# A change to a kernel

A Trainium2 kernel in Tile. Each change is traced through the code before it is run; then its result is given, and at the end why.

## The inputs

From the reference program:

~~~python
D_MODEL = 1024
BATCH = 1
SEQ = 256
DEPTH = 2
N_A_LAYERS = DEPTH // 2
N_B_LAYERS = DEPTH - N_A_LAYERS
POOL_WINDOWS = (2, 4, 8, 16)
N_POOL_GROUPS = len(POOL_WINDOWS)
POOL_GROUP = D_MODEL // N_POOL_GROUPS
HEAD_DIM = 128
N_HEADS = D_MODEL // HEAD_DIM
MOBA_BLOCK = 256
MOBA_TOPK = 3
Q_CHUNK = 64
D_FF = ((8 * D_MODEL // 3 + 255) // 256) * 256
ROPE_THETA = 10000.0
EPS = 1e-6
N_SUBLAYERS = 3
N_MOD = 3 * N_SUBLAYERS
MACARON_WEIGHT = 0.5
DEPTH_2 = 1
CHUNK = 64
Q_BLOCK = 128
SSM_WIDTH = 1024
SSM_GROUP = 16
SSM_GROUPS = SSM_WIDTH // SSM_GROUP
SSM_STATE = 64
DT_MIN = 1e-3
DT_MAX = 1e-1
MLA_HEADS = 16
QK_NOPE = 64
QK_ROPE = 32
V_HEAD = 64
Q_LORA = 256
KV_LORA = 256
MLA_WIDTH = MLA_HEADS * V_HEAD
ROPE_BASE = 10000.0
IN_SPLITS = (SSM_WIDTH, SSM_WIDTH, Q_LORA, KV_LORA, QK_ROPE, MLA_WIDTH, D_MODEL, D_MODEL)
IN_WIDTH = sum(IN_SPLITS)
_drawn_inputs = setup_inputs
def setup_inputs(seed=0):
    out = dict(first_inputs(seed))
    for name, value in second_inputs(seed + 1).items():
        if name != "x":
            out[name + "_2"] = value
    return out
def setup_inputs(seed=0):
    import zlib
    import numpy as np
    out = dict(_drawn_inputs(seed))
    spreads = {}
    factors = {'kv_norm': 5.585,
     'k_norm': 8.0,
     'q_norm': 8.0,
     'b_ada_2': 5.838,
     'g_pre_2': 8.0,
     'ssm_log_dt_2': 31.88,
     'ssm_a_re_2': 64.0,
     'ssm_a_im_2': 24.328,
     'ssm_b_re_2': 36.48,
     'ssm_b_im_2': 36.208,
     'ssm_c_re_2': 35.024,
     'ssm_c_im_2': 37.456,
     'b_glu_2': 64.0,
     'g_q_norm_2': 8.0,
     'g_kv_norm_2': 8.0,
     'g_post_2': 64.0}
    for name, (base, spread) in spreads.items():
        noise = np.random.default_rng([zlib.crc32(name.encode()), seed]).standard_normal(out[name].shape)
        drawn = base * np.exp(spread * noise) if base else spread * noise
        out[name] = __import__('jax').numpy.asarray(drawn.astype(out[name].dtype))
    for name, factor in factors.items():
        out[name] = (out[name] * factor).astype(out[name].dtype)
    return out
~~~

## The kernel

This version passes the check below. Parts that the changes do not touch are left out, as marked.

~~~python
from collections import deque
from contextlib import ExitStack
import numpy as np
import concourse.bass as bass
import concourse.tile as tile
from concourse import mybir
F32 = mybir.dt.float32
F32R = mybir.dt.float32r
BF = mybir.dt.bfloat16
I32 = mybir.dt.int32
AF = mybir.ActivationFunctionType
OP = mybir.AluOpType
PSUM = bass.MemoryType.PSUM
D = 1024
T = 256
KB = 8
FF = 2816
FB = 22
# ... lines 19 to 24 stand in the diff
def lead(l, f):
    return 3 if (l, f) == (0, 0) else 2
def _tiles_a(w, order=None):
    k, n = w.shape
    return w.reshape(k // 128, 128, n // 128, 128).transpose(2, 0, 1, 3)
def _pack(blocks):
    b = blocks.reshape(-1, 8, 128, 128)
    return np.ascontiguousarray(b.transpose(0, 2, 1, 3)).reshape(-1, 128, 1024)
def _pack_a(w):
    return _pack(_tiles_a(w).reshape(-1, 128, 128))
def _pack_b(w, width):
    k, n = w.shape
    t = w.reshape(k // 128, 128, n // width, width // 128, 128).transpose(2, 0, 3, 1, 4)
    return _pack(t.reshape(-1, 128, 128))
def _cols(v):
    return np.asarray(v).reshape(-1, 128).T
NADA = 184
ADA_PAIR = [m * 8 + k for k in range(8) for m in (0, 1)]
# ... lines 43 to 51 stand in the diff
def prepare(I):
    I = {k: np.asarray(v) for k, v in I.items()}
    A = {}
    A["xT"] = np.ascontiguousarray(I["x"][0].T.reshape(8, 128, T).transpose(1, 0, 2))
    A["c1"] = I["c"].reshape(1, D)
    A["c2"] = I["c_2"].reshape(1, D)
    rows, bias = [], []
    for l in range(2):
        wt = np.ascontiguousarray(I["ada_w"][l].T).reshape(72, 128, D)
        bt = I["ada_b"][l].reshape(72, 128)
        rows.append(wt[ADA_LAYER])
        bias.append(bt[ADA_LAYER])
        if l == 0:
            rows.append(np.ascontiguousarray(I["kv_ada_w"].T).reshape(16, 128, D))
            bias.append(I["kv_ada_b"].reshape(16, 128))
    rows.append(np.ascontiguousarray(I["w_ada_2"][0].T).reshape(24, 128, D))
    bias.append(I["b_ada_2"][0].reshape(24, 128))
    rows = np.concatenate(rows, 0).reshape(NADA, 128, D)
    A["ada"] = np.stack([np.ascontiguousarray(rows[j].reshape(128, 8, 128).transpose(2, 1, 0)).reshape(128, D)
                         if j in ON_PE else rows[j] for j in ADA_SEQ], 0)
    A["cc"] = np.ascontiguousarray(np.stack([_cols(I["c"][0]), _cols(I["c_2"][0])], 1))
    A["adab"] = np.ascontiguousarray(np.concatenate(bias, 0).T)
    A["cols"] = np.ascontiguousarray(np.concatenate(
        [_cols(I["norm_g"]), _cols(I["kv_norm"]), _cols(I["g_pre_2"]), _cols(I["g_post_2"]),
         _cols(I["pool_scale"]), _cols(I["b_glu_2"]), _cols(I["g_q_norm_2"]), _cols(I["g_kv_norm_2"])], 1))
    for l in range(2):
        for f in range(2):
            w = I["ffn_w_in"][l, f].reshape(8, 128, 2, FB, 128).transpose(3, 0, 2, 1, 4)
            n = lead(l, f)
            A[f"win{l}{f}"] = _pack(np.concatenate(
                [w[:n].transpose(1, 0, 2, 3, 4).reshape(-1, 128, 128), w[n:].reshape(-1, 128, 128)], 0))
            A[f"wout{l}{f}"] = _pack_a(I["ffn_w_out"][l, f])
    pw = I["pool_w"][0].reshape(4, 2, 128, 2, 128).transpose(0, 1, 3, 2, 4)
    A["wpool"] = _pack(np.ascontiguousarray(pw).reshape(-1, 128, 128))
    A["wkv"] = _pack_b(I["w_kv"], 512)
    A["wq"] = _pack_b(I["w_q"][0], 512)
    A["wo"] = _pack_a(I["w_o"][0])
    A["kqg"] = np.concatenate([I["k_norm"].reshape(1, 128), I["q_norm"].reshape(1, 128)], 1)
# ... lines 90 to 107 left out
    A["w2"] = np.concatenate(
# ... lines 109 to 113 left out
    A["pos"] = I["positions_2"].reshape(1, T)
# ... lines 115 to 120 left out
    A["ssv"] = np.ascontiguousarray(np.stack(
# ... lines 122 to 124 left out
    A["ssbc"] = np.ascontiguousarray(bc.reshape(128, 4, 16, 2, 16).transpose(2, 0, 1, 3, 4))
    dsk = I["ssm_d_2"][0].reshape(16, 4, 16).transpose(1, 2, 0)
    A["ssd"] = np.ascontiguousarray(np.concatenate([dsk, dsk], 1)).reshape(128, 16)
    f = np.float32
    A["k_ident"] = np.eye(128, dtype=f)
    q, k = np.arange(128)[:, None], np.arange(128)[None]
    A["k_mask"] = np.stack([np.where(k <= q, 0, -1e30), np.where(k // 64 <= q // 64, 0, -1e30)], 1).astype(f)
    A["k_fold"] = (((q - k) % 32 == 0) & (q >= 64) & (k >= 64)).astype(f)
# ... lines 133 to 136 left out
    A["k_rope"] = np.stack([np.concatenate([cs, cs], 1), np.concatenate([sn, -sn], 1)], 0).astype(f) \
# ... lines 138 to 141 left out
    A["k_freq"] = np.stack([inv2[r], sg], 1).astype(f)
    pm = np.zeros((128, 4, 384), f)
    for gi, w in enumerate((2, 4, 8, 16)):
# ... lines 145 to 150 left out
    A["k_pool"] = pm
    A["k_eye16"] = (np.arange(128)[:, None] % 16 == np.arange(16)[None]).astype(f)
    return A
def flat(ap):
    return ap.rearrange("p a b -> p (a b)")
class Stream:
    def __init__(self, nc, raw, hl, sched, depth, ahead):
        self.nc, self.raw, self.hl, self.sched = nc, raw, hl, sched
        self.depth, self.ahead = depth, ahead
        self.tiles, self.split_t = {}, {}
        self.nd = self.ns = self.nh = 0
    def dma(self, upto):
        while self.nd < min(upto, len(self.sched)):
            src, i = self.sched[self.nd]
            t = self.raw.tile([128, 8, 128], F32, name="wraw")
            self.nc.sync.dma_start(flat(t), src[i])
            self.tiles[self.nd] = t
            self.nd += 1
    def split(self, upto):
        while self.ns < min(upto, len(self.sched)):
            self.dma(self.ns + 1)
            raw = self.tiles.pop(self.ns)
            hi = self.hl.tile([128, 8, 128], F32R, name="whi")
            lo = self.hl.tile([128, 8, 128], F32R, name="wlo")
            self.nc.scalar.copy(hi, raw)
            self.nc.vector.tensor_sub(lo, raw, hi.bitcast(F32))
            self.split_t[self.ns] = (hi, lo)
            self.ns += 1
            self.dma(self.ns + self.depth)
    def next(self, hold=False):
        if not hold:
            self.split(self.nh + self.ahead)
        r = self.split_t.pop(self.nh)
        self.nh += 1
        if self.nh >= 6 and self.ahead < HLB - 1:
            self.ahead += 1
            self.depth = RAWB
        return r
class Kernel:
    def __init__(self, nc, tc, h, ctx, dbg=None):
        self.nc, self.tc, self.h, self.ctx = nc, tc, h, ctx
        self.dbg = dbg or {}
        self.bg = deque()
# ... lines 194 to 199 stand in the diff
    def pool(self, name, bufs=1, **kw):
        return self.ctx.enter_context(self.tc.tile_pool(name=name, bufs=bufs, **kw))
    def ps(self, tag):
        return self.psum.tile([128, 512], F32, name="ps" + tag, tag="ps" + tag)
    def plan(self, items, halves, skip=0):
        self.drain()
        self.bg.extend(items)
        self.rate = len(items) / max(1, halves)
        self.credit = -self.rate * skip
    def tick(self):
        self.credit += self.rate
        while self.bg and self.credit >= 1.0:
            self.credit -= 1.0
            self.bg.popleft()()
    def drain(self):
        while self.bg:
            self.bg.popleft()()
        if self.last >= 0 and self.last + 1 < NADA and ADA_SEQ[self.last + 1] in ON_PE:
            for x in range(1, 4):
# ... lines 219 to 236 stand in the diff
        mm(out, hi[:, b], ah, start=first, stop=False)
        mm(out, lo[:, b], ah, start=False, stop=False)
        mm(out, hi[:, b], al, start=False, stop=last)
    def mm3b(self, out, ah, al, whi, wlo, first, last):
        mm = self.nc.tensor.matmul
        mm(out, ah, whi, start=first, stop=False)
        mm(out, ah, wlo, start=False, stop=False)
        mm(out, al, whi, start=False, stop=last)
    def gemv_dma(self, i):
        if i < NADA and i not in self.graw:
            t = self.gpool.tile([128, D], F32, name="graw")
            self.nc.sync.dma_start(t, self.h["ada"][i])
# ... lines 249 to 255 stand in the diff
        if j >= 160 and not self.c2_in:
            self.c2_in = True
            self.nc.sync.dma_start(self.cb, self.h["c2"].to_broadcast([128, D]))
        junk = self.jpool.tile([128, D], BF, name="junk")
# ... lines 260 to 275 stand in the diff
            for i in range(n):
                nc.scalar.copy(self.grow[32 * i:32 * i + 1], ps[32 * i:32 * i + 1, :128])
            self.defer(fin3)
        def fin3():
            nc.tensor.transpose(ps[:, 256:384], self.grow, self.ident)
            nc.vector.tensor_copy(self.modc[:, js[0]:js[0] + n], ps[:, 256:256 + 32 * n:32])
            self.done.update(js)
        return mm, fin, fin3
    def gemvs(self, a, b):
        return [lambda j=j: self.gemv(j) for j in range(a, b) if j not in ON_PE]
    def need(self, a):
        for j in range(*a.indices(NADA)):
            while j not in self.done:
                self.bg.popleft()()
    def mod_ap(self, l, m):
        base = {0: 0, 1: 88, "kv": 72, "p2": 160}[l]
        if l in (0, 1) and m < 2:
            return slice(base + m, base + 16, 2)
        return slice(base + 8 * m, base + 8 * m + 8)
    def gains(self, l, ms, mc, gcol):
        V = self.nc.vector
        g = self.small.tile([128, 2, 8], F32, name="gain")
        a = self.mod_ap(l, mc)
        self.need(a)
        self.need(self.mod_ap(l, ms))
        V.scalar_tensor_tensor(g[:, 0], self.modc[:, a], 1.0, self.adab[:, a], op0=OP.add, op1=OP.add)
        V.scalar_tensor_tensor(g[:, 0], self.cols[:, gcol:gcol + 8], 32.0, g[:, 0], op0=OP.mult, op1=OP.mult)
        a = self.mod_ap(l, ms)
        V.tensor_add(g[:, 1], self.modc[:, a], self.adab[:, a])
# ... lines 305 to 311 stand in the diff
        if w is not None:
            V.tensor_scalar_mul(g, g, w)
        return g
    def st_begin(self, n):
        self.st_n, self.st_i = n, 0
        self.st_acc = [self.tmp.tile([128, T], F32, name="stacc", bufs=1)]
        self.st_last = self.tmp.tile([128, T], F32, name="stlast", bufs=1)
    def st_add(self, src, eng=None, late=None):
        nc = self.nc
        i, n = self.st_i, self.st_n
        self.st_i += 1
        if i == n - 1:
            nc.scalar.activation(self.st_last, src, AF.Square)
        elif i == 0:
            nc.scalar.activation(self.st_acc[0], src, AF.Square)
        elif late is not None and len(self.st_acc) == 1:
            self.st_acc.append(self.tmp.tile([128, T], F32, name="rbs", bufs=1))
            nc.scalar.activation(self.st_acc[1], src, AF.Square)
        else:
            sq = self.tmp.tile([128, T], F32, name="stsq", bufs=2)
            nc.scalar.activation(sq, src, AF.Square)
            acc = self.st_acc[late is not None]
            if late is not None:
                late.append(lambda: nc.vector.tensor_add(acc, acc, sq))
            else:
                (eng or nc.gpsimd).tensor_add(acc, acc, sq)
    def st_half(self, dim, gap=None):
        nc = self.nc
        self.gap = self.gemv_pe(gap) if gap else None
        if gap:
            self.gap[0](0, 3)
        self.st_ps = self.ps("C")
        n = len(self.st_acc) + 1
        for i, acc in enumerate(self.st_acc):
# ... lines 346 to 349 left out
    def st_finish(self):
        nc = self.nc
        ps = self.st_ps
        m = self.small.tile([128, 2], F32, name="stm")
# ... lines 354 to 357 left out
        nc.vector.reduce_sum(m, ps[:, 0:2 * n].rearrange("p (a b) -> p a b", a=2), axis=mybir.AxisListType.X)
        nc.vector.tensor_scalar_add(m, m, self.st_dim * EPS)
        r = self.small.tile([128, 2], F32, name="strs")
        nc.gpsimd.tensor_tensor(r, m, self.mhalf[:, 0:2], op=OP.pow)
        if self.gap:
            self.gap[0](3, 6)
            self.more()
        for th in range(2):
            nc.tensor.transpose(ps[:, 256 + th * 128:256 + (th + 1) * 128],
                                r[:, th:th + 1].to_broadcast([128, 128]), self.ident)
        if self.gap:
            self.gap[0](6, 8)
        return ps[:, 256:]
    def mod_a(self, rb, g, hi, kb):
        nc = self.nc
        hr = self.tmp.tile([128, T], F32, name="hraw", bufs=2)
        nc.vector.scalar_tensor_tensor(hr, self.X[:, kb], g[:, 0, kb:kb + 1], rb, op0=OP.mult, op1=OP.mult)
        nc.scalar.activation(hi[:, kb], hr, AF.Identity, bias=g[:, 1, kb:kb + 1])
        return hr
    def mod_b(self, hr, g, hi, lo, kb):
        self.nc.vector.scalar_tensor_tensor(lo[:, kb], hr, g[:, 1, kb:kb + 1], hi[:, kb].bitcast(F32),
                                            op0=OP.add, op1=OP.subtract)
    def modulated(self, rb, g, hi, lo):
        prev = None
        for kb in range(KB):
            hr = self.mod_a(rb, g, hi, kb)
            if kb == 2 and self.gap:
                self.gap[1]()
                self.gap = None
            if prev:
                self.mod_b(*prev)
            prev = (hr, g, hi, lo, kb)
        self.mod_b(*prev)
    def newh(self):
        hi = self.hpool.tile([128, KB, T], F32R, name="hhi")
        lo = self.hpool.tile([128, KB, T], F32R, name="hlo")
        return hi, lo
    def update(self, kb, ps, g, eng=None, late=None):
        self.nc.vector.scalar_tensor_tensor(self.X[:, kb], ps, g[:, kb:kb + 1], self.X[:, kb],
                                            op0=OP.mult, op1=OP.add)
        self.st_add(self.X[:, kb], eng, late)
    def ffn(self, hh, hl, gate_fn, n0, gap, pre, feed=None):
        nc = self.nc
        with self.tc.tile_pool(name="ffn", bufs=1) as fp:
            shi = fp.tile([128, FB, T], F32R, name="shi")
            slo = fp.tile([128, FB, T], F32R, name="slo")
            def act(i, pg, pu):
                sg = self.tmp.tile([128, T], F32, name="sg", bufs=2)
                nc.scalar.activation(sg, pg[:, :T], AF.Silu)
# ... lines 407 to 413 stand in the diff
            for k in range(KB):
                if feed:
                    feed(k)
                for i in range(n0):
                    for x in range(2):
                        if b % 8 == 0:
                            hi, lo = self.next()
                        self.mm3(pp[i][x][:, :T], hi, lo, b % 8, hh[:, k], hl[:, k], k == 0, k == 7)
                        b += 1
# ... lines 423 to 436 stand in the diff
            for n in range(KB):
                if n == KB - 2:
                    self.drain()
                p = self.ps("AB"[n % 2])
                for k in range(FB):
                    b = n * FB + k
                    if b % 8 == 0:
                        hi, lo = self.next(b >= 168)
                    self.mm3(p[:, :T], hi, lo, b % 8, shi[:, k], slo[:, k], k == 0, k == FB - 1)
                self.defer(self.update, n, p[:, :T], g)
            self.pre = pre()
            self.flush()
            self.st_half(D, gap)
    def proj_a(self, ah, al, evac, kb=KB, tiles=8, tags="AB", T_=T):
        hi = lo = None
        for n in range(tiles):
            p = self.ps(tags[n % len(tags)])
            for k in range(kb):
                b = n * kb + k
                if b % 8 == 0:
                    hi, lo = self.next()
                self.mm3(p[:, :T_], hi, lo, b % 8, ah[:, k], al[:, k], k == 0, k == kb - 1)
            evac(n, p[:, :T_])
    def pool_mixer(self, hh, hl, gate_fn, pre):
        nc = self.nc
        with self.tc.tile_pool(name="poolm", bufs=1) as pp:
            pm = pp.tile([128, 4, 384], F32, name="pm")
            nc.gpsimd.dma_start(pm, self.h["k_pool"])
            z = pp.tile([128, 2, D], F32, name="pz")
            for pr in range(2):
                hi, lo = self.next(True)
                for g2 in range(2):
                    gi = 2 * pr + g2
                    p = self.ps("AB"[g2])
                    for th in range(2):
                        for k in range(2):
                            kb = 2 * gi + k
                            w = (g2 * 2 + k) * 2
                            t = slice(th * 128, th * 128 + 128)
                            self.mm3b(p[:, th * 256:(th + 1) * 256], hh[:, kb, t], hl[:, kb, t],
                                      flat(hi[:, w:w + 2]), flat(lo[:, w:w + 2]), k == 0, k == 1)
# ... lines 478 to 480 left out
            self.st_begin(KB)
            late = []
            for n in range(KB):
# ... lines 484 to 488 left out
                prev, late = late, []
                self.update(n, p[:, :T], g, None, late if n % 2 else None)
                for f in prev:
                    f()
            self.pre = pre()
            self.st_half(D, "gpool")
    def qk_chunk(self, p, nch, th, ssq, kind):
        nc, V = self.nc, self.nc.vector
# ... lines 497 to 503 left out
        nc.gpsimd.tensor_tensor(s, s, self.mhalf[:, 0:4], op=OP.pow)
# ... lines 505 to 513 left out
        V.tensor_mul(m1, p3, tb[:, 0, th:th + 1, :].to_broadcast([128, 4, 128]))
        V.tensor_mul(m2, p3, tb[:, 1, th:th + 1, :].to_broadcast([128, 4, 128]))
# ... lines 516 to 525 left out
    def proj_b(self, ah, al, ncs, evac, kb=KB):
        hi = lo = None
        for nch in range(ncs):
            pp = [self.ps("A"), self.ps("B")]
            for k in range(kb):
                if (nch * kb + k) % 2 == 0:
                    hi, lo = self.next()
                w = ((nch * kb + k) % 2) * 4
                for th in range(2):
                    t = slice(th * 128, th * 128 + 128)
                    self.mm3b(pp[th], ah[:, k, t], al[:, k, t], flat(hi[:, w:w + 4]),
                              flat(lo[:, w:w + 4]), k == 0, k == kb - 1)
            evac(nch, pp)
    def rope_table(self, i, kind, w):
        nc, V = self.nc, self.nc.vector
# ... lines 541 to 543 left out
        nc.sync.dma_start(gb, self.h["kqg"][:, i * 128:(i + 1) * 128].to_broadcast([128, 128]))
        for a in range(2):
            V.scalar_tensor_tensor(t[:, a], t[:, a], w, gb[:, None, :].to_broadcast([128, 2, 128]),
                                   op0=OP.mult, op1=OP.mult)
        self.ropeT = {kind: t}
    def kv_project(self, hh, hl):
        nc = self.nc
        with self.tc.tile_pool(name="kvt", bufs=1) as self.ap:
# ... lines 552 to 554 left out
            def evac(nch, pp):
                while pend:
                    pend.pop(0)()
                if nch < 2:
                    for th in range(2):
                        m1 = self.qk_chunk(pp[th], nch, th, ssq, "k")
                        pend.append(lambda m1=m1, nch=nch, th=th: self.qk_transpose(m1, self.KT, nch, th))
                else:
                    for th in range(2):
                        nc.scalar.copy(self.VV[:, th, (nch - 2) * 512:(nch - 1) * 512], pp[th])
            self.proj_b(hh, hl, 4, evac)
    def attention(self, hh, hl, gate_fn, pre):
        nc, V = self.nc, self.nc.vector
        with self.tc.tile_pool(name="attn", bufs=1) as self.ap:
# ... lines 569 to 574 left out
            def evac(nch, pp):
                while pend:
                    pend.pop(0)()
                for th in range(2):
                    m1 = self.qk_chunk(pp[th], nch, th, rq, "q")
                    pend.append(lambda m1=m1, nch=nch, th=th: self.qk_transpose(m1, QT, nch, th))
            self.proj_b(hh, hl, 2, evac)
            while pend:
                pend.pop(0)()
            P, PT = {}, {}
            def s1(h):
                ps = self.ps("A")
                P[h] = self.softmax(ps, QT[:, h], self.KT[:, h], 0,
# ... lines 588 to 590 left out
            def s3(h):
                pt = PT.pop(h)
                po = self.ps("D")
                d = slice(h * 128, h * 128 + 128)
                nc.tensor.matmul(po[:, :256], self.VV[:, 0, d], pt[:, :256], start=True, stop=False)
                nc.tensor.matmul(po[:, 128:256], self.VV[:, 1, d], pt[:, 256:], start=False, stop=True)
                nc.scalar.copy(oh[:, h], po[:, :T])
                V.tensor_sub(ol[:, h], po[:, :T], oh[:, h].bitcast(F32))
            for it in range(10):
# ... lines 600 to 603 left out
                if it in (2, 5):
                    mm, fin, fin3 = self.gemv_pe("att0" if it == 2 else "att1")
                    mm(0, 8)
                if 0 <= it - 2 < 8:
                    s3(it - 2)
                if it in (3, 6):
                    fin()
                    self.pending.clear()
# ... lines 612 to 615 left out
            self.st_begin(KB)
# ... lines 617 to 620 left out
            self.st_half(D, "g11")
    def softmax(self, ps, q, k, which, scale, scales):
        nc, V = self.nc, self.nc.vector
# ... lines 624 to 628 left out
        mx = self.small.tile([128, 6], F32, name="smx", bufs=4)
        V.reduce_max(mx[:, 0:1], ps[:, 0:128], axis=mybir.AxisListType.X)
        V.reduce_max(mx[:, 1:2], ps[:, 128:384], axis=mybir.AxisListType.X)
        if scales is None:
            V.tensor_scalar_mul(mx[:, 2:4], mx[:, 0:2], -scale(0))
        else:
            V.scalar_tensor_tensor(mx[:, 2:4], mx[:, 0:2], -1.0, scales, op0=OP.mult, op1=OP.mult)
# ... lines 636 to 643 left out
    def p_transpose(self, p):
        nc = self.nc
        pt = self.ps("B")
# ... lines 647 to 651 left out
    def setup(self):
        nc, h = self.nc, self.h
        self.psum = self.pool("psum", bufs=2, space=PSUM)
        const = self.pool("const")
        self.small = self.pool("small", bufs=3)
        self.tmp = self.pool("tmp", bufs=2)
        self.xpool = self.pool("xp")
        self.hpool = self.pool("hp")
        self.wraw = self.pool("wraw", bufs=RAWB)
        self.whl = self.pool("whl", bufs=HLB)
        self.last = -1
        self.done, self.graw, self.c2_in = set(), {}, False
        def load(name, shape):
            t = const.tile(shape, F32, name=name)
            nc.sync.dma_start(t, h[name])
            return t
        self.X = self.xpool.tile([128, KB, T], F32, name="X")
        self.modc = const.tile([128, NADA], F32, name="modc")
        self.load = load
        self.const = const
    def phase1(self):
        nc, h = self.nc, self.h
        const, load = self.const, self.load
        w = []
        for l in range(2):
            w += self.wsched(f"win{l}0", 44) + self.wsched(f"wout{l}0", 22)
            w += self.wsched("wpool", 2) if l == 0 else self.wsched("wq", 8) + self.wsched("wo", 8)
            w += self.wsched(f"win{l}1", 44) + self.wsched(f"wout{l}1", 22)
            if l == 0:
                w += self.wsched("wkv", 16)
        w += self.wsched("w2", 93)
        self.ws = Stream(nc, self.wraw, self.whl, w, RAWB, HLB - 1)
        with ExitStack() as p1:
            self.gpool = p1.enter_context(self.tc.tile_pool(name="gemv", bufs=3))
# ... lines 686 to 702 stand in the diff
            nc.gpsimd.memset(self.grow, 0.0)
            self.mhalf = const.tile([128, 64], F32, name="mhalf")
            nc.vector.memset(self.mhalf, -0.5)
            self.identb = const.tile([128, 128], BF, name="identb")
            self.maskb = const.tile([128, 2, 128], BF, name="maskb")
# ... lines 708 to 743 stand in the diff
                g = self.gate(0, 5, None)
                nc.vector.tensor_mul(g, g, self.cols[:, 72:80])
                return g
            for l in range(2):
                base = 88 * l
                if l == 0:
                    hh, hl = h0
                else:
                    hh, hl = self.newh()
                    g = self.gains(l, 0, 1, 24 * l)
                    self.modulated(rb_next, g, hh, hl)
                if l == 0:
                    self.plan(self.gemvs(16, 64), 55, 6)
                else:
                    self.plan(self.merge(self.gemvs(base + 16, base + 48), ssm[2]), 60, 3)
                self.ffn(hh, hl, half_gate(l, 2), lead(l, 0), f"g{l}0",
                         lambda: self.gains(l, 3, 4, 24 * l + 8), feed if l == 0 else None)
                self.dump(f"d_x{l}0", self.X)
# ... lines 762 to 768 left out
                else:
                    self.attention(hh, hl, lambda: self.gate(1, 5, None), pre)
                self.dump(f"d_x{l}1", self.X)
# ... lines 772 to 775 left out
                self.ffn(hh, hl, half_gate(l, 8), lead(l, 1), "g01" if l == 0 else None,
                         lambda: self.gains("kv", 0, 1, 48) if l == 0 else self.gains("p2", 0, 1, 56))
                self.dump(f"d_x{l}2", self.X)
                self.drain()
                if l == 0:
# ... lines 781 to 789 left out
                    self.dump("d_KT", self.KT)
                    self.dump("d_VV", self.VV)
    @staticmethod
    def merge(a, b):
        out, ia, ib = [], 0, 0
        while ia < len(a) or ib < len(b):
            if ib >= len(b) or (ia < len(a) and ia * len(b) <= ib * len(a)):
                out.append(a[ia])
                ia += 1
            else:
                out.append(b[ib])
                ib += 1
        return out
    def vround(self, out, x, w):
        V = self.nc.vector
        V.tensor_scalar(out, x, w, MAGIC, op0=OP.mult, op1=OP.add)
        V.tensor_scalar_add(out, out, -MAGIC)
    def vexp(self, out, x, pool):
        V = self.nc.vector
        sh = list(x.shape)
# ... lines 810 to 814 left out
        V.scalar_tensor_tensor(r, k, -0.693359375, x, op0=OP.mult, op1=OP.add)
        V.scalar_tensor_tensor(r, k, 2.12194440e-4, r, op0=OP.mult, op1=OP.add)
        V.tensor_scalar(k, k, -127.0, 128.0, op0=OP.max, op1=OP.min)
        V.tensor_scalar(pi, k, 127.0, 8388608.0, op0=OP.add, op1=OP.mult)
        V.tensor_scalar_mul(p, r, 1.0 / 5040)
        for f in (720, 120, 24, 6, 2, 1):
            V.scalar_tensor_tensor(p, p, 1.0 / f, r, op0=OP.add, op1=OP.mult)
        V.scalar_tensor_tensor(out, p, 1.0, pi.bitcast(F32), op0=OP.add, op1=OP.mult)
    def vreduce(self, out, x, pool):
        V = self.nc.vector
        k = pool.tile(list(x.shape), F32, name="ek%d" % x.shape[-1], bufs=1)
        self.vround(k, x, 0.15915494309189535)
        V.scalar_tensor_tensor(out, k, -6.28125, x, op0=OP.mult, op1=OP.add)
        V.scalar_tensor_tensor(out, k, -TWO_PI_B, out, op0=OP.mult, op1=OP.add)
        V.scalar_tensor_tensor(out, k, -TWO_PI_C, out, op0=OP.mult, op1=OP.add)
        V.tensor_scalar(out, out, -3.1415925, 3.1415925, op0=OP.max, op1=OP.min)
    def vabs(self, out, x):
        self.nc.vector.scalar_tensor_tensor(out, x, -1.0, x, op0=OP.mult, op1=OP.max)
    def p2_consts(self):
        const = self.const
        self.CS = const.tile([128, T], F32, name="CS")
        self.PW = const.tile([128, 2, 8, 32], F32, name="PW")
        self.PR = const.tile([128, 2, 9, 32], F32, name="PR")
        self.A8 = const.tile([128, 3, 32], F32, name="A8")
        self.Fc = const.tile([128, 2, 32], F32, name="Fc")
        self.halfpi = const.tile([128, 1], F32, name="halfpi")
# ... lines 841 to 845 left out
    def ssm_items(self):
        nc, V, S, h = self.nc, self.nc.vector, self.nc.scalar, self.h
# ... lines 848 to 850 left out
        add = items.append
        def load0():
# ... lines 853 to 855 left out
            V.tensor_copy(flat(self.maskb), mk)
# ... lines 857 to 865 left out
            nc.sync.dma_start(st["pi"], h["pos"].to_broadcast([128, T]))
        add(load0)
# ... lines 868 to 935 left out
        for f in (par1, par2, par3, pos1, pos2, par4, par5):
            add(f)
        for i in range(1, 8, 2):
            add(lambda i=i: powers(i, min(i + 2, 8)))
        add(par6)
# ... lines 941 to 945 left out
        def bbar(b):
# ... lines 947 to 949 left out
            f = [self.Fc[:, x, 2 * b:2 * b + 2, None].to_broadcast([128, 2, 16]) for x in range(2)]
# ... lines 951 to 959 left out
        def cprod(out, x0, x1, pw, b, n, part, neg):
            p = slice(2 * b, 2 * b + 2)
            P = [pw[:, x, :, p].rearrange("p t q -> p q t")[:, :, :, None].to_broadcast([128, 2, n, 16])
                 for x in range(2)]
            X = [x[:, :, None, :].to_broadcast([128, 2, n, 16]) for x in (x0, x1)]
            m = [sp.tile([128, 2, 9, 16], F32, name="cm%d" % x, bufs=1)[:, :, :n] for x in range(2)]
            if part == 0:
                V.tensor_mul(m[0], X[0], P[0])
                V.tensor_mul(m[1], X[1], P[1])
                V.tensor_sub(out, m[0], m[1])
            else:
                V.tensor_mul(m[0], X[0], P[1])
                V.tensor_mul(m[1], X[1], P[0])
                if neg:
                    V.scalar_tensor_tensor(out, m[0], -1.0, m[1], op0=OP.mult, op1=OP.subtract)
# ... lines 975 to 999 left out
        def rmat(b):
# ... lines 1001 to 1011 left out
            V.scalar_tensor_tensor(o[:, :16], st["e16"], st["sd"][:, b:b + 1], ps[:, :16], op0=OP.mult, op1=OP.add)
            nc.sync.dma_start(self.Rd[:, b].rearrange("p j x -> j p x"), o)
        for b in range(17):
            if b < 16:
                for f in (lambda b=b: bbar(b), lambda b=b: ctab(b, 0), lambda b=b: ctab(b, 1),
                          lambda b=b: gtab(b, 0), lambda b=b: gtab(b, 1)):
                    add(f)
            if b:
                add(lambda b=b: gtrans(b - 1))
                add(lambda b=b: rmat(b - 1))
# ... lines 1022 to 1024 left out
    def hilo(self, hi, lo, src, w=None):
        S, V = self.nc.scalar, self.nc.vector
        if w is None:
            S.copy(hi, src)
            V.tensor_sub(lo, src, hi.bitcast(F32))
        else:
            S.activation(hi, src, AF.Copy, scale=w)
            V.scalar_tensor_tensor(lo, src, w, hi.bitcast(F32), op0=OP.mult, op1=OP.subtract)
    def phase2(self):
        nc, V, S, h = self.nc, self.nc.vector, self.nc.scalar, self.h
        pool = self.pool
        pp = pool("p2")
        glat = self.small.tile([128, 4], F32, name="glat")
        V.tensor_scalar_mul(glat, self.cols[:, 96:100], 16.0)
        hb = self.small.tile([128, 8], F32, name="hb")
        V.tensor_scalar_mul(hb, self.cols[:, 88:96], 0.5)
# ... lines 1041 to 1046 left out
        MM = pp.tile([128, KB, T], F32, name="MM")
        yh = pp.tile([128, KB, T], F32R, name="yh")
        yl = pp.tile([128, KB, T], F32R, name="yl")
# ... lines 1050 to 1070 left out
        for k in range(KB):
            for i in range(5):
                if b % 8 == 0:
                    hi, lo = self.next()
                self.mm3(pl[i][:, :T], hi, lo, b % 8, hh[:, k], hl[:, k], k == 0, k == KB - 1)
# ... lines 1076 to 1080 left out
        for i, src in enumerate((hh, hl)):
            t = sv.tile([128, KB, 2, 128], F32R, name="hp%d" % i, bufs=1)
# ... lines 1083 to 1088 left out
            hp.append(t)
        def latent(i):
            st = {}
            def one():
                self.st_begin(2)
                self.st_add(lat[:, 2 * i])
                self.st_add(lat[:, 2 * i + 1])
            def two():
                self.st_half(256)
            def three():
                rb = self.st_finish()
                for n in (2 * i, 2 * i + 1):
                    t = self.tmp.tile([128, T], F32, name="hraw", bufs=2)
                    V.scalar_tensor_tensor(t, lat[:, n], glat[:, n:n + 1], rb, op0=OP.mult, op1=OP.mult)
# ... lines 1103 to 1114 left out
        def v_mm(ch):
            pv = self.ps("D")
# ... lines 1117 to 1129 left out
        for q in range(4):
            pa = [self.ps("A"), self.ps("B")]
            for half in range(2):
# ... lines 1133 to 1135 left out
                for kk in range(4):
                    k = half * 4 + kk
                    for x in range(2):
                        self.mm3b(pa[x][:, :256], hp[0][:, k, x], hp[1][:, k, x], flat(hi[:, 2 * kk:2 * kk + 2]),
                                  flat(lo[:, 2 * kk:2 * kk + 2]), k == 0, k == 7)
            self.defer(u_evac, q, pa)
        self.flush()
# ... lines 1143 to 1146 left out
        with self.tc.tile_pool(name="mla", bufs=1) as self.ap:
            m = [self.ap.tile([128, 2, 32], F32, name="rm%d" % i, bufs=2) for i in range(2)]
            ar = self.A8[:, 0:1].to_broadcast([128, 2, 32])
# ... lines 1150 to 1159 left out
        zz = pb_.tile([128, KB, T], F32, name="zzs")
        tg = pb_.tile([128, KB, T], F32, name="tgs")
        ghi, glo = yh, yl
        with self.tc.tile_pool(name="ssy", bufs=2) as sy:
            TT, HH = {}, {}
            def thload(ch):
# ... lines 1166 to 1168 left out
                nc.gpsimd.memset(flat(tt), 0.0)
# ... lines 1170 to 1176 left out
            def br_evac(n, p):
                V.scalar_tensor_tensor(MM[:, n], MM[:, n], 1.0, p, op0=OP.add, op1=OP.mult)
            self.proj_a(yh, yl, br_evac, tags="CD")
            self.dump("d_MM", MM)
            def zs_evac(n, p):
                t = self.tmp.tile([128, T], F32, name="sg", bufs=2)
                S.activation(t, p, AF.Tanh, scale=0.5)
                V.scalar_tensor_tensor(zz[:, n], t, 1.0, p, op0=OP.add, op1=OP.mult)
            YF = sy.tile([128, KB, T], F32, name="YF", bufs=1)
            Y = {}
            def y_mm(ch):
# ... lines 1188 to 1190 left out
                py = self.ps("A")
# ... lines 1192 to 1208 left out
            def y_tr(ih):
                for t4 in range(2):
                    pt = self.ps("B")
# ... lines 1212 to 1222 left out
            def gelu(i):
# ... lines 1224 to 1227 left out
                V.tensor_scalar(a, a, 0.044715, 1.0, op0=OP.mult, op1=OP.add)
                V.tensor_mul(a, a, y)
                S.activation(b, a, AF.Tanh, scale=0.7978845608028654)
                V.scalar_tensor_tensor(a, b, 1.0, y, op0=OP.add, op1=OP.mult)
# ... lines 1232 to 1240 left out
        for n in range(KB):
            pa, pb = self.ps("A"), self.ps("B")
            for p in (pa, pb):
                hi, lo = self.next()
                for k in range(KB):
                    self.mm3(p[:, :T], hi, lo, k, ghi[:, k], glo[:, k], k == 0, k == 7)
            t = self.tmp.tile([128, T], F32, name="sg", bufs=2)
            r = self.tmp.tile([128, T], F32, name="sf", bufs=2)
            S.activation(t, pb[:, :T], AF.Tanh, bias=hb[:, n:n + 1], scale=0.5)
            V.scalar_tensor_tensor(t, t, 1.0, zz[:, n], op0=OP.add, op1=OP.mult)
            V.scalar_tensor_tensor(r, pa[:, :T], self.cols[:, 80 + n:81 + n], t, op0=OP.add, op1=OP.mult)
            self.hilo(rh[:, n], rl[:, n], r, 0.25)
        pc_ = self.pool("p2c")
        mh = pc_.tile([128, KB, T], F32R, name="mh")
        ml = pc_.tile([128, KB, T], F32R, name="ml")
        def brs_evac(n, p):
            t = self.tmp.tile([128, T], F32, name="sg", bufs=2)
            V.scalar_tensor_tensor(t, tg[:, n], 1.0, p, op0=OP.add, op1=OP.mult)
# ... lines 1259 to 1262 left out
        gpost = self.gate("p2", 2, None)
        V.scalar_tensor_tensor(gpost, gpost, -1.0, self.cols[:, 64:72], op0=OP.add, op1=OP.mult)
        V.tensor_scalar_mul(gpost, gpost, 32.0)
        O = zz
        self.st_begin(KB)
        def out_evac(n, p):
            S.activation(O[:, n], p, AF.Copy, scale=gpost[:, n:n + 1])
            self.st_add(p)
        self.proj_a(mh, ml, out_evac, tags="AB")
        self.st_half(D)
        rb = self.st_finish()
        for n in range(KB):
            V.tensor_mul(O[:, n], O[:, n], rb)
            (nc.gpsimd if n % 2 else V).tensor_add(O[:, n], O[:, n], self.X[:, n])
            if n % 2:
                nc.sync.dma_start(h["out"][:, n - 1:n + 1], O[:, n - 1:n + 1])
    def mla(self, hh, hl, lhi, llo, krs, MM, yh, yl):
        nc, V, S = self.nc, self.nc.vector, self.nc.scalar
        ap = self.ap
        KT = ap.tile([128, 16, T], F32, name="mKT")
        VM = ap.tile([128, 2, D], F32, name="mV")
        tgm = MM
        nc.sync.dma_start(KT[64:128], krs[64:128, None, :].to_broadcast([64, 16, T]))
        def kn_evac(n, p):
            S.copy(KT[0:64, 2 * n], p[0:64])
            S.copy(KT[0:64, 2 * n + 1], p[64:128])
        self.proj_a(lhi[:, 2:], llo[:, 2:], kn_evac, kb=2, tags="CD")
# ... lines 1290 to 1292 left out
        self.proj_b(lhi[:, 2:], llo[:, 2:], 2, v_evac, kb=2)
        scale = 96.0 ** -0.5
        Q, Z, P, PT, PO = {}, {}, {}, {}, {}
        def s1(hd):
            P[hd] = self.softmax(self.ps("A"), Q[hd], KT[:, hd], 1, lambda th: scale, None)
        def s2(hd):
            PT[hd] = self.p_transpose(P.pop(hd))
        def s3(hd):
            pt = PT.pop(hd)
            i, x = divmod(hd, 2)
            if x == 0:
                PO[i] = self.ps("D")
# ... lines 1305 to 1308 left out
            if x:
                y = self.tmp.tile([128, T], F32, name="sf", bufs=2)
                V.scalar_tensor_tensor(y, PO.pop(i)[:, :T], 0.5, Z.pop(i), op0=OP.mult, op1=OP.mult)
# ... lines 1312 to 1322 left out
        def tile8():
            hi, lo = self.next()
            p = self.ps("C")
            for k in range(KB):
                self.mm3(p[:, :T], hi, lo, k, hh[:, k], hl[:, k], k == 0, k == 7)
            return p[:, :T]
        def zm(n):
# ... lines 1330 to 1333 left out
            V.scalar_tensor_tensor(Z[n], t, 1.0, p, op0=OP.add, op1=OP.mult)
# ... lines 1335 to 1337 left out
        for grp in range(4):
            hi, lo = self.next()
            q = ap.tile([128, 4, T], F32, name="mQ", bufs=2)
            for pr in range(2):
# ... lines 1342 to 1348 left out
                V.tensor_mul(q[64:128, 2 * pr:2 * pr + 2], p3[64:128],
                             self.CS[64:128, None, :].to_broadcast([64, 2, T]))
# ... lines 1351 to 1375 left out
def kernel(**inputs):
# ... lines 1377 to 1383 left out
    h["out"] = nc.dram_tensor("out", (128, KB, T), F32, kind="ExternalOutput").ap()
# ... lines 1385 to 1388 left out
    return np.ascontiguousarray(o.transpose(1, 0, 2).reshape(D, T).T).reshape(1, T, D)
~~~

## The check

Each version is built for the chip and then run in the instruction-level simulator with its race detector on. The run must end, and the outputs must be finite and agree with the reference within bounds. A version can fail by a data race, a semaphore race, a deadlock, NaN or inf, wrong values, a read of memory that it has not written, or a refusal by the build. The simulator fills memory that was never written with NaN and refuses most reads of bytes that still belong to an earlier tile. Tile gives a tile its slot at its first write; tiles of one tag take their slots in the order in which the code first writes them, while other ready work may be reordered; a deadlock over slots is found when the kernel is built. The race detector takes semaphore waits and drains, with what follows from them, as order. Queue order serves between TensorE's matmuls and transposes, except in the row-tile case below; on another engine it does not order a compute instruction's write after an earlier compute instruction's read, whatever the distance. It also counts as data races, when nothing orders them, two engines on one PSUM bank and 32-partition quadrant, reads included; two matmuls from different row tiles of one tiling mode into one bank and quadrant; and two Pool instructions in which different Q7 cores both read or both write the same 16 partitions, the cores being counted from each operand's start partition. A wait on an engine's compute instruction covers its earlier compute instructions. Most reads of SBUF or PSUM bytes last written under another tensor's name are refused, padding included.

## Change 1, to the kernel above

~~~diff
--- before.py
+++ after.py
@@ -19,6 +19,7 @@
 EPS = 1e-6
 PI = 3.141592653589793
 RAWB, HLB = 5, 5
+LAG = 1
 MAGIC = 12582912.0
 TWO_PI_B = 0.00193500518798828125
 TWO_PI_C = float(2 * PI - 6.28125 - TWO_PI_B)
@@ -43,9 +44,10 @@
 ADA_LAYER = ADA_PAIR + list(range(16, 72))
 GAPS = {"g00": (64, 65, 66), "gpool": (88, 89, 90), "g01": (104, 105, 106), "g10": (128, 129, 130),
         "att0": (136, 137, 138), "att1": (139, 140, 141), "g11": (152, 153, 154)}
-ON_PE = {j for r in GAPS.values() for j in r}
-ADA_SEQ = []
-for a0, a1, gap in ((0, 64, "g00"), (64, 64, "gpool"), (64, 104, "g01"), (104, 136, "g10"), (0, 0, "att0"),
+HEAD_PE = ()
+ON_PE = {j for r in GAPS.values() for j in r} | {2 * k + x for k in HEAD_PE for x in (0, 1)}
+ADA_SEQ = list(range(16))
+for a0, a1, gap in ((16, 64, "g00"), (64, 64, "gpool"), (64, 104, "g01"), (104, 136, "g10"), (0, 0, "att0"),
                     (0, 0, "att1"), (136, 152, "g11"), (152, 184, None)):
     ADA_SEQ += [j for j in range(a0, a1) if j not in ON_PE] + list(GAPS.get(gap, ()))
 ADA_POS = {j: i for i, j in enumerate(ADA_SEQ)}
@@ -194,6 +196,7 @@
         self.pending = deque()
         self.rate = 0.0
         self.credit = 0.0
+        self.calls = 0
     def dump(self, name, t):
         if name in self.dbg:
             self.nc.sync.dma_start(self.h[name], t)
@@ -219,18 +222,20 @@
                 self.gemv_dma(self.last + x)
     def next(self, hold=False):
         w = self.ws.next(hold)
-        self.flush()
+        self.calls += 1
+        self.flush(self.calls)
         if not hold:
             self.tick()
         return w
     def more(self):
         if self.ws.ns < self.ws.nh + HLB - 1:
             self.ws.split(self.ws.ns + 1)
-    def defer(self, f, *a):
-        self.pending.append((f, a))
-    def flush(self):
-        now, self.pending = self.pending, deque()
-        for f, a in now:
+    def defer(self, f, *a, lag=1):
+        self.pending.append((self.calls + lag, f, a))
+    def flush(self, upto=None):
+        upto = self.calls + 99 if upto is None else upto
+        while self.pending and self.pending[0][0] <= upto:
+            _, f, a = self.pending.popleft()
             f(*a)
     def mm3(self, out, hi, lo, b, ah, al, first, last):
         mm = self.nc.tensor.matmul
@@ -249,7 +254,7 @@
             self.graw[i] = t
     def gemv_tile(self, j):
         i = self.last = ADA_POS[j]
-        for x in range(3):
+        for x in range(1 if i < 14 else 3):
             self.gemv_dma(i + x)
         return self.graw.pop(i)
     def gemv(self, j):
@@ -260,16 +265,16 @@
         self.nc.vector.scalar_tensor_tensor(junk, self.gemv_tile(j), 1.0, self.cb, op0=OP.mult, op1=OP.mult,
                                             accum_out=self.modc[:, j:j + 1])
         self.done.add(j)
-    def gemv_pe(self, key):
+    def gemv_pe(self, key, ts=None):
         nc = self.nc
-        js = GAPS[key]
-        ts = [self.gemv_tile(j) for j in js]
+        js = GAPS[key] if ts is None else key
+        ts = ts or [self.gemv_tile(j) for j in js]
         n = len(js)
         ps = self.ps("C")
         x = int(js[0] >= 160)
-        def mm(lo, hi):
+        def mm(lo, hi, rows=range(n)):
             for k in range(lo, hi):
-                for i in range(n):
+                for i in rows:
                     nc.tensor.matmul(ps[32 * i:32 * i + 1, :128], self.cc[:, x, k:k + 1],
                                      ts[i][:, k * 128:(k + 1) * 128], start=k == 0, stop=k == KB - 1)
         def fin():
@@ -305,7 +310,7 @@
         return g
     def gate(self, l, m, w):
         V = self.nc.vector
-        g = self.small.tile([128, 8], F32, name="gate")
+        g = self.small.tile([128, 8], F32, name="gate8")
         a = self.mod_ap(l, m)
         self.need(a)
         V.scalar_tensor_tensor(g, self.modc[:, a], 1.0, self.adab[:, a], op0=OP.add, op1=OP.add)
@@ -407,7 +412,7 @@
                 s = self.tmp.tile([128, T], F32, name="sf", bufs=2)
                 nc.vector.tensor_mul(s, sg, pu[:, :T])
                 nc.scalar.copy(shi[:, i], s)
-                nc.vector.tensor_sub(slo[:, i], s, shi[:, i].bitcast(F32))
+                self.defer(nc.vector.tensor_sub, slo[:, i], s, shi[:, i].bitcast(F32))
             tags = ("AB", "DD", "AB")
             pp = [[self.ps(t) for t in tags[i]] for i in range(n0)]
             b = 0
@@ -423,14 +428,14 @@
             for i in range(n0):
                 self.defer(act, i, *pp[i])
             for i in range(n0, FB):
-                pg, pu = self.ps("A"), self.ps("B")
+                pg, pu = [self.ps(t) for t in tags[i % 3]]
                 for half in range(2):
                     hi, lo = self.next()
                     for kk in range(4):
                         k = half * 4 + kk
                         self.mm3(pg[:, :T], hi, lo, 2 * kk, hh[:, k], hl[:, k], k == 0, k == 7)
                         self.mm3(pu[:, :T], hi, lo, 2 * kk + 1, hh[:, k], hl[:, k], k == 0, k == 7)
-                self.defer(act, i, pg, pu)
+                self.defer(act, i, pg, pu, lag=min(LAG, 2 * (FB - 1 - i) + 1))
             g = gate_fn()
             self.st_begin(KB)
             hi = lo = None
@@ -686,17 +691,21 @@
             self.jpool = p1.enter_context(self.tc.tile_pool(name="junk", bufs=1))
             self.kvp = p1.enter_context(self.tc.tile_pool(name="kvp", bufs=1))
             self.cb = self.jpool.tile([128, D], F32, name="cb")
+            self.KT = self.kvp.tile([128, 8, T], F32, name="KT")
+            self.VV = self.kvp.tile([128, 2, D], F32, name="VV")
+            crow = self.VV[0:1, 0]
+            nc.sync.dma_start(crow, h["c1"])
             for i in range(2):
                 nc.sync.dma_start(self.X[:, 4 * i:4 * i + 4], h["xT"][:, 4 * i:4 * i + 4])
-            nc.sync.dma_start(self.cb, h["c1"].to_broadcast([128, D]))
             self.gemv_dma(0)
+            self.cc = load("cc", [128, 2, 8])
             self.gemv_dma(1)
             self.ident = load("k_ident", [128, 128])
             self.cols = load("cols", [128, 100])
             self.adab = load("adab", [128, NADA])
-            self.cc = load("cc", [128, 2, 8])
-            self.gemv_dma(2)
-            self.ws.dma(RAWB)
+            self.ws.dma(1)
+            onesr = const.tile([1, 128], F32, name="onesr")
+            nc.vector.memset(onesr, 1.0)
             self.ones = const.tile([128, 1], F32, name="ones")
             nc.vector.memset(self.ones, 1.0)
             self.grow = const.tile([128, 128], F32, name="grow")
@@ -708,36 +717,76 @@
             self.p2_consts()
             self.sp = p1.enter_context(self.tc.tile_pool(name="ssmb", bufs=2))
             ssm = self.ssm_items()
-            self.KT = self.kvp.tile([128, 8, T], F32, name="KT")
-            self.VV = self.kvp.tile([128, 2, D], F32, name="VV")
+            spare = {}
+            for i, k in enumerate(HEAD_PE):
+                t = (flat(self.KT), self.VV.rearrange("p a b -> p (a b)"))[i % 2]
+                spare[k] = [t[:, :D], t[:, D:]]
+            def head_dma(k, n):
+                for x in range(2):
+                    if k in spare:
+                        nc.sync.dma_start(spare[k][x], h["ada"][2 * k + x])
+                    else:
+                        self.gemv_dma(2 * k + x)
+                self.ws.dma(n)
+            def head_gemv(k, x):
+                self.last = 2 * k + 1
+                if k not in spare:
+                    self.gemv(2 * k + x)
+                    return
+                if x == 0:
+                    pe[k] = self.gemv_pe((2 * k, 2 * k + 1), spare[k])
+                pe[k][0](0, KB, (x,))
+                if x == 1:
+                    pe[k][1]()
+                    self.flush()
+            pe = {}
             self.st_begin(KB)
-            for kb in range(KB):
-                self.st_add(self.X[:, kb], nc.vector)
+            for i in range(2):
+                p = self.ps("D")
+                nc.tensor.matmul(p, onesr, crow[:, i * 512:(i + 1) * 512], start=True, stop=True)
+                nc.scalar.activation(self.cb[:, i * 512:(i + 1) * 512], p, AF.Silu)
+                for kb in range(4):
+                    self.st_add(self.X[:, 4 * i + kb], nc.vector)
+            nc.scalar.activation(self.cc[:, 0], self.cc[:, 0], AF.Silu)
+            head_dma(1, 2)
             self.st_half(D)
-            nc.scalar.activation(self.cb, self.cb, AF.Silu)
-            nc.scalar.activation(self.cc[:, 0], self.cc[:, 0], AF.Silu)
-            self.gemv(0)
+            head_gemv(0, 0)
+            head_gemv(0, 1)
+            head_dma(2, 3)
             rb = self.st_finish()
-            self.gemv(1)
+            weights = [0, 0, 3, 3, 4, 5, 6, 7]
+            splits = [1, 2, 3, 3, 4, 5, 6, 6]
             rbs = self.tmp.tile([128, T], F32, name="rbs", bufs=1)
             nc.scalar.copy(rbs, rb)
             g0 = self.small.tile([128, 2, 8], F32, name="gain")
             h0 = self.newh()
+            weights = [0, 0, 3, 3, 4, 5, 6, 7]
+            weights = [0, 0, 3, 3, 4, 5, 6, 7]
+            splits = [1, 2, 3, 3, 4, 5, 6, 6]
+            V = nc.vector
+            hg = self.small.tile([128, 2, 8], F32, name="gate")
+            V.tensor_scalar_add(hg[:, 1], self.adab[:, 1:16:2], 1.0)
+            V.tensor_scalar_mul(hg[:, 0], self.cols[:, 0:8], 32.0)
+            V.tensor_mul(hg[:, 1], hg[:, 1], hg[:, 0])
             def feed(k):
-                V = nc.vector
-                self.ws.ahead = self.ws.depth = 2
+                self.ws.ahead = self.ws.depth = 0
                 c = slice(k, k + 1)
                 a = slice(2 * k + 1, 2 * k + 2)
-                V.scalar_tensor_tensor(g0[:, 0, c], self.modc[:, a], 1.0, self.adab[:, a], op0=OP.add, op1=OP.add)
-                V.scalar_tensor_tensor(g0[:, 0, c], self.cols[:, c], 32.0, g0[:, 0, c], op0=OP.mult, op1=OP.mult)
+                V.scalar_tensor_tensor(g0[:, 0, c], self.modc[:, a], hg[:, 0, c], hg[:, 1, c],
+                                       op0=OP.mult, op1=OP.add)
                 a = slice(2 * k, 2 * k + 1)
                 V.tensor_add(g0[:, 1, c], self.modc[:, a], self.adab[:, a])
                 hr = self.mod_a(rbs, g0, h0[0], k)
-                if k < 7:
-                    self.gemv(2 * k + 2)
+                if k + 1 < KB:
+                    head_gemv(k + 1, 0)
                 self.mod_b(hr, g0, h0[0], h0[1], k)
-                if k < 7:
-                    self.gemv(2 * k + 3)
+                self.ws.split(splits[k])
+                if k + 1 < KB:
+                    head_gemv(k + 1, 1)
+                else:
+                    self.ws.ahead = self.ws.depth = 2
+                if k + 3 < KB:
+                    head_dma(k + 3, weights[k + 3])
             def half_gate(l, m):
                 return lambda: self.gate(l, m, 0.5)
             def pool_gate():
~~~

### Trace

1. Hunks in order.
- Constants: LAG=1; HEAD_PE empty; ADA_SEQ begins with range(16), the rest from 16.
- Kernel state: a `calls` counter; `pending` holds (due, f, a); `flush(upto)`.
- `gemv_tile`: prefetch 1 instead of 3 for i<14 (tag graw, 3 slots).
- `gemv_pe`: optional `ts`, `rows`.
- `gate`: tag gate8.
- `act`: the slo subtraction is deferred; FFN PSUM tags rotate AB, DD, AB.
- phase1: KT/VV allocated earlier; `crow` is a row of VV; `cb` comes from a matmul with `onesr`; new head DMA/gemv order; `hg`; split schedule in `feed`.

2. ADA order. No GAPS entry lies below 16, so the old sequence also began 0..15 and position equals j there. `gemv_dma(2*k+x)` therefore fetches row 2k+x. With HEAD_PE empty, `spare` is {} and every `k not in spare` branch takes `self.gemv`; the PE head path is dead code. ADA_PAIR puts m=0 at 2k and m=1 at 2k+1, matching the slices in `feed`.

3. Does every graw row arrive in code before its gemv? Rows 0,1 are issued early; head_dma(1) gives 2,3; head_dma(2) gives 4,5; feed(0) runs gemv 2,3 then issues 6,7; feed(4) runs 10,11 then issues 14,15; feed(5) runs 12,13; feed(6) runs 14,15. gemv(14) has i=14, skips 14 and 15 as present, adds 16. `pop` never misses.

4. Slots: graw has 3, yet DMA 3 is coded before gemv(0), which releases slot 0. Is that a cycle? gemv(0) needs row 0 and `cb`; `cb` needs `crow` (first sync DMA), `onesr` and two matmuls. None of them sits behind DMA 3. DMA 5 waits for gemv(2) in feed(0), which needs row 2, already issued, and no later transfer. DMA 7 waits for gemv(4), whose row 4 is ahead of it. Weight tile 2 may queue behind DMA 5, but it is first read by split(3) in feed(2), after gemv(2). Each wait points to work independent of the waiting transfer, so no cycle forms.

5. Weight stream. next() falls at b=0,8,16,24,32,40, that is k=0,1,2,4,5,6. Splits by then are 1,2,3,4,5,6; call n needs ns of n+1: 1,2,3,4,5,6. All match, and `split(self.nh + 0)` adds none. At the sixth next ahead rises to 1 and depth to 5, but feed(7) resets both to 0, then 2. DMA counts: raw 3 at k=1, 4 at k=2, 5 at k=3, 6 at k=4; at most three raw tiles wait, within 5. The call after feed asks split(8): two hi/lo pairs in 5 slots. The tick credit starts at minus six rates, so no background gemv comes before feed ends.

6. `cb`: `nc.tensor.matmul(p, onesr, crow[:, i*512:(i+1)*512], start=True, stop=True)` has K=1, M=128, N=512 fp32, exactly one bank. Both operands start at partition 0. `onesr` is memset and `crow` is loaded from c1 earlier, under VV's name. The product is 1.0*c in every partition; ScalarE applies Silu into both halves of `cb` before any gemv. The two psD tiles are read by those activations before ffn's D tiles reuse them. VV is entirely rewritten by `nc.scalar.copy(self.VV[:, th, ...])` for nch 2 and 3, and that write waits for the matmul reads under Tile. `cc` is loaded before its in-place Silu.

7. `hg`: hg1=(adab+1)*32g and hg0=32g, over adab columns 1,3,..15. g0 = modc*hg0+hg1 = 32g(modc+1+adab), the old formula. The scalar is a [128,1] pointer. Tag "gate" is now used only by `hg`, gates use "gate8", so no shape is mixed. X statistics still make 8 st_add calls, in order 0..7.

8. Flush: next increments calls and runs entries due at or before it. All lags are 1, since min(1, odd≥1)=1, so due values never decrease. An entry added during that flush is due at calls+1 and stays for the next call, as before. An unbounded flush also runs what is added within it, in order. `pending.clear()` works on the deque; ffn's own flush has emptied any subtraction first.

9. Is slo written before its reads? act(3) is deferred after i=3, runs at i=4 half 0, and its subtraction at half 1. The last: act(21) runs at b=0 of the output loop and defers its subtraction, which is issued at b=8's next. slo[:,21] is first read at k=21 (b=21), later in code, so Tile sees a true dependence. act(20)'s subtraction runs at i=21 half 1. For n0=2 or 3 all subtractions are issued by i=n0 half 1.

10. Tag sf has 2 slots, and with n0=3 acts 0,1,2 run in one flush while sub0, sub1 come at the next call. s2's multiply must wait for s0, last read by sub0. sub0 depends on s0 and copy0 only, not on s2 or later PSUM tiles, so it is ready work that may be placed ahead of the multiply. sg2 waits only for mul0. What about matmuls between? Tile i=3 takes A,B slots of i=0, freed by act0. No loop closes; this costs a delay.

11. PSUM rotation: A and B hold i=0 and i=2; D,D holds i=1. i=3 (AB) needs act0; i=4 (DD) needs act1, issued at i=3 half 0; i=5 (AB) needs act2; i=6 needs act3, issued at i=4 half 0. The allocation precedes `next()`, but the first write follows it, so releasing acts precede. i=21 is AB (21%3=0), and the output loop's A at n=0 uses the slot of i=20 or earlier; 20%3=2 is AB, whose act ran at i=21. Banks stay whole per tile, so ScalarE/VectorE reads and PE writes on a live bank are ordered by Tile.

12. Space: added are onesr (512 B a partition) and a few small gate slots. The total cannot be formed from the printed lines, and growth is small.

13. Weighing. The riskiest accesses are the deferred slo[:,21] write, closed by the next() at b=8 before k=21, and the out-of-order slot releases for graw and sf, closed because the releasing instructions depend on nothing waiting. No fault was found; the forecast is a pass, with residual risk of a slot deadlock at build.

Verdict before the run: it passes the check (chance of passing: 83 in 100).

### Result

The version deadlocked.

~~~text
DeadlockException: Deadlock detected!
Tile sf_518 (needed by I-519, InstTensorTensor from kernel.py::413) is waiting for a slot of tag 'sf' (without tag= or offset=, a tile's tag is its name) of pool 'tmp' (bufs=2); all of that tag's slots are held by sf_508, sf_513.
Tile wraw_555 (needed by I-556, InstDMACopy from kernel.py::168) is waiting for a slot of tag 'wraw' (without tag= or offset=, a tile's tag is its name) of pool 'wraw' (bufs=5); all of that tag's slots are held by wraw_498, wraw_504, wraw_549, wraw_551, wraw_553.
If the tiles on a line above must be live at the same time, raise bufs= for their tag or give some of them another tag.
  line 1434, in kernel: with tile.TileContext(nc) as tc:
~~~

## Trying a fix

I-519 is the multiply at line 413, `nc.vector.tensor_mul(s, sg, pu[:, :T])`. With `lead(0, 0)` equal to 3, one flush runs `act` for 0, 1 and 2. The first two `s` tiles, likely sf_508 and sf_513, fill both slots; the third, sf_518, needs the first back. Its last reader is now deferred by `self.defer(nc.vector.tensor_sub, ...)` to the next call, after I-519 on the same engine. Step 10 saw this wait but trusted reordering; the build did not find that order. The `wraw` line fits as a follow-on: releasing its oldest tile needs the later VectorE subtraction in `split`. A repair must code the first subtraction before the third multiply. Doing so only for `i < n0 - 2` adds no slot and keeps every other deferral; the `n0 == 2` flushes fit two slots.

~~~diff
--- before.py
+++ after.py
@@ -413,5 +413,8 @@
                 nc.vector.tensor_mul(s, sg, pu[:, :T])
                 nc.scalar.copy(shi[:, i], s)
-                self.defer(nc.vector.tensor_sub, slo[:, i], s, shi[:, i].bitcast(F32))
+                if i < n0 - 2:
+                    nc.vector.tensor_sub(slo[:, i], s, shi[:, i].bitcast(F32))
+                else:
+                    self.defer(nc.vector.tensor_sub, slo[:, i], s, shi[:, i].bitcast(F32))
             tags = ("AB", "DD", "AB")
             pp = [[self.ps(t) for t in tags[i]] for i in range(n0)]
~~~

In the three-tile flush the first subtraction now precedes the third multiply in code, so a slot of sf is free. The second and third subtractions run at the next call, before `act` 3, and later tiles hold one slot at a time. Values and space stay unchanged. The remaining risk is a fault hidden behind this early build stop, in left-out lines, in the space total or in the simulator; a pass remains likely. Chance of passing: 82 in 100.

The patched version passed the check.

The run confirms that two slots of `sf` suffice once act 0 subtracts at once; that the `wraw` wait was a consequence fits, since it went too. It does not show why the scheduler failed to lift the later subtraction, and the patched version was not run on a chip. The "must" in the reasoning for the patch was too strong: the message also offers a larger `bufs` for the tag, which was not tried and whose space cannot be summed from the printed lines. The patch cures the fault for the check. It gives up the deferral of one subtraction, in the `ffn` call whose `n0` is 3.

## Why change 1 failed

A tile takes its slot at its first write, and tiles of one tag are first written in code order, so a slot must come free through readers that the build can place before the waiting write. The check's terms give the order; the message shows every slot held. In the passing kernel the subtraction followed the copy directly, so each act's last reader preceded the next act's multiply.

On a chip. The build stops while the instructions are being ordered, so no program exists and nothing reaches a chip.

The trace in hindsight. Step 10 had the right place and numbers: two slots, three acts in one flush, subtractions at the next call. It then closed with "it is ready work that may be placed ahead of the multiply" and "this costs a delay". "May be reordered" promises no such rescue. The printed code has a whole `self.ws.next(hold)` with its splits and DMAs before the second `flush`, and the multiplies and the subtractions all run on `nc.vector`.

Step 13 repeated the error: "the releasing instructions depend on nothing waiting" ignored that, for `sf`, they share the waiting engine. Step 4's independence argument for `graw` is different: its wait is on a DMA, while the releasing gemvs are VectorE work coded later. The message does not list that tag, and the patched version passed with those lines unchanged.

To carry over. When a change defers a tile's last reader, count the tiles of that tag that are first written in code from that tile on, itself included, up to the deferred reader, the batched lead-in among them; if that exceeds `bufs` and `tc.manual_schedule` fixes the engine's order, do not count on the scheduler lifting a later reader on the same engine over a write that finds every slot held.
